# A change to a kernel

A Trainium2 kernel in raw Bass. Each change is traced through the code before it is run; then its result is given, and at the end why.

## The inputs

From the reference program:

~~~python
D_MODEL = 1024
BATCH = 1
SEQ = 256
DEPTH = 2
D_MIX = D_MODEL
N_MIXERS = 4
D_GROUP = D_MIX // N_MIXERS
MLA_HEADS = 4
MLA_Q_RANK = D_MODEL // 4
MLA_KV_RANK = D_MODEL // 8
MLA_NOPE = 64
MLA_ROPE = 32
MLA_V = D_GROUP // MLA_HEADS
ROPE_THETA = 10000.0
CONV_WIDTH = 3
CONV_CH = D_GROUP
POOL_WINDOWS = (2, 4, 8, 16)
POOL_GROUPS = len(POOL_WINDOWS)
POOL_CH = D_GROUP // POOL_GROUPS
SWA_HEADS = 4
SWA_KV_HEADS = 2
SWA_HEAD_DIM = D_GROUP // SWA_HEADS
SWA_WINDOW = 128
BLOCK = 128
D_FF = -(-8 * D_MODEL // (3 * 256)) * 256
RMS_EPS = 1e-6
IN_SPLITS = (MLA_Q_RANK, MLA_KV_RANK, MLA_ROPE,
             CONV_CH, CONV_CH, CONV_CH,
             D_GROUP,
             SWA_HEADS * SWA_HEAD_DIM,
             SWA_KV_HEADS * SWA_HEAD_DIM,
             SWA_KV_HEADS * SWA_HEAD_DIM)
D_IN = sum(IN_SPLITS)
CHUNK = 64
SSD_HEAD_DIM = 64
SSD_WIDTH = D_MODEL // 2
SSD_HEADS = SSD_WIDTH // SSD_HEAD_DIM
SSD_GROUPS = 2
SSD_HPG = SSD_HEADS // SSD_GROUPS
TOP_K = 2
def setup_inputs(seed=0):
    out = dict(first_inputs(seed))
    for name, value in second_inputs(seed + 1).items():
        if name != "x":
            out[name + "_2"] = value
    return out
def setup_inputs(seed=0):
    import zlib
    import numpy as np
    out = dict(_drawn_inputs(seed))
    spreads = {}
    factors = {'ssd_conv_b_2': 4.088,
     'ssd_norm_g_2': 4.958,
     'rwkv_w2_2': 4.193,
     'rwkv_a0_2': 4.867,
     'rwkv_ln_g_2': 22.036,
     'rwkv_ln_b_2': 8.0,
     'gla_b_a_2': 5.821,
     'gla_norm_g_2': 8.0,
     'moe_b_rg_2': 22.44,
     'moe_b_re_2': 5.044}
    for name, (base, spread) in spreads.items():
        noise = np.random.default_rng([zlib.crc32(name.encode()), seed]).standard_normal(out[name].shape)
        drawn = base * np.exp(spread * noise) if base else spread * noise
        out[name] = jnp.asarray(drawn.astype(out[name].dtype))
    for name, factor in factors.items():
        out[name] = (out[name] * factor).astype(out[name].dtype)
    return out
~~~

## The kernel

This version passes the check below. Parts that the changes do not touch are left out, as marked.

~~~python
from contextlib import ExitStack
import numpy as np
import concourse.bass as bass
from concourse import mybir
F32 = mybir.dt.float32
F32R = mybir.dt.float32r
BF16 = mybir.dt.bfloat16
ALU = mybir.AluOpType
ACT = mybir.ActivationFunctionType
AX = mybir.AxisListType
P = 128
D = 1024
S = 256
DT = D // P
SB = S // P
DEPTH = 2
RMS_EPS = 1e-6
LN_EPS = 1e-5
NEG = -1.0e30
HEADS = 4
# ... lines 21 to 30 left out
C = 32
# ... lines 32 to 43 left out
ALPHA = float((2 * DEPTH) ** 0.25)
# ... lines 45 to 89 left out
        self.eng, self.sem, self.n = eng, sem, 0
    def link(self, ins):
        self.n += 1
        ins.then_inc(self.sem, 1)
        self.eng.wait_ge(self.sem, self.n)
class Stage:
# ... lines 96 to 109 left out
    def sem(self, name):
        s = self.ctx.enter_context(self.nc.semaphore(f"{self.name}_{name}"))
        self.sems.append(s)
        return s
    def sb(self, name, shape, dt=F32, **kw):
        return self.ctx.enter_context(self.nc.sbuf_tensor(f"{self.name}_{name}", shape, dt, **kw))
    def ps(self, name, shape, dt=F32):
        return self.ctx.enter_context(self.nc.psum_tensor(f"{self.name}_{name}", shape, dt))
def bc(ap, n, axis):
    ap = ap.unsqueeze(axis)
    return ap.broadcast_to([n if i == axis else d for i, d in enumerate(ap.shape)])
def norm_engines(k, st, x, out, gain, eps, bias=None, tag="n", sq=None, tmp=None, psum=None):
    ln = bias is not None
    if sq is None:
        sq = st.sb(tag + "_sq", [P, DT, S]) if ln or out is x else out
    if tmp is None:
        tmp = [st.sb(tag + "_" + n, [P, S]) for n in ("lnv", "rstd", "mean")[:3 if ln else 2]]
    lnv, rstd, mean = tmp if ln else (*tmp, None)
    if psum is None:
        psum = st.ps(tag + "_ps", [P, 2, 512])
    folded = st.sem(tag + "_folded")
    centered = st.sem(tag + "_centered")
    scaled = st.sem(tag + "_scaled")
    squares = st.sem(tag + "_squares")
    sums = st.sem(tag + "_sums")
    rstd_ready = st.sem(tag + "_rstd_ready")
    ln_done = st.sem(tag + "_ln_done")
    normed = st.sem(tag + "_normed")
    src = out if ln else x
    extra = 1 if ln else 0
    def vector(dve, ch, between=None, early=None, free=None):
# ... lines 141 to 194 left out
def two_norms_engines(k, st, x, first_gain, gain, bias, sq, sq2, small, tmp, psum):
    lnv, rstd, mean = tmp
    small_set, squared, folded, centered, squares, sums, ln_done, rstd_ready, scaled, normed = [
# ... lines 198 to 246 left out
    def __init__(self, st, tag, sizes, slots, split_slots=2):
# ... lines 248 to 254 left out
        self.split = st.sem(tag + "_split")
# ... lines 256 to 280 left out
def product3(pe, out, stationary, moving, n, split=None):
    (sh, sl), (mh, ml) = stationary, moving
    for kk in range(n):
        if split is not None:
            pe.wait_ge(split, kk + 1)
        pe.matmul(out, sh(kk), mh(kk), start=kk == 0, stop=False)
        pe.matmul(out, sh(kk), ml(kk), start=False, stop=False)
        ins = pe.matmul(out, sl(kk), mh(kk), start=False, stop=kk == n - 1)
# ... lines 289 to 294 left out
        self.split = st.sem(tag + "_split")
# ... lines 296 to 312 left out
class Kit:
    def __init__(self, nc, ctx):
# ... lines 315 to 320 left out
        self.ln = ctx.enter_context(nc.sbuf_tensor("ln_gains", [P, DEPTH + 1, 2 * DT], F32))
        self.gains_loaded = ctx.enter_context(nc.semaphore("gains_loaded"))
        self.constants_set = ctx.enter_context(nc.semaphore("constants_set"))
        self.eps = {RMS_EPS: self.eps_sb[:, 0:1], LN_EPS: self.eps_sb[:, 1:2], 64e-5: self.eps_sb[:, 2:3],
                    1e-12: self.eps_sb[:, 3:4], 1.0: self.eps_sb[:, 4:5], RMS_EPS * LN_EPS: self.eps_sb[:, 5:6]}
    def c(self, name):
        at, n = CONST[name]
        if at >= N_KEPT:
            return self.const1[:, at - N_KEPT:at - N_KEPT + n]
        return self.const[:, at:at + n]
# ... lines 331 to 339 left out
def ffn_order():
    order = []
# ... lines 342 to 356 left out
        self.split = self.sem("split")
# ... lines 358 to 390 left out
        self.vecs = self.sb("vecs", [P, DEPTH, N_V1])
# ... lines 392 to 394 left out
        self.sq = self.sb("sq", [P, DT, S])
        self.lnv = self.sb("lnv", [P, S])
        self.rstd = self.sb("rstd", [P, S])
# ... lines 398 to 401 left out
def load_first(sp, k, f, ring, a):
# ... lines 403 to 408 left out
    early = 2 * P
# ... lines 410 to 419 left out
class PreNorm:
# ... lines 421 to 423 left out
        self.split = st.sem("x_split")
        self.squares = st.sem("squares")
        self.sums = st.sem("sums")
        self.ln_done = st.sem("ln_done")
        self.rstd_ready = st.sem("rstd_ready")
# ... lines 429 to 439 left out
    def scale(self, act):
        act.wait_ge(self.sums, 1)
        if self.first:
            act.wait_ge(self.k.constants_set, 7)
        act.activation(self.f.lnv[:], self.bank[:, 0:S], ACT.Ln, bias=self.k.eps[RMS_EPS], scale=1.0 / D)\
            .then_inc(self.ln_done, 1)
        act.wait_ge(self.ln_done, 1)
        act.activation(self.f.rstd[:], self.f.lnv[:], ACT.Exp, scale=-0.5).then_inc(self.rstd_ready, 1)
    def rest(self, dve):
        if self.first:
            dve.wait_ge(self.f.vec_loaded, 16)
        for t in range(DT):
# ... lines 452 to 454 left out
            dve.scalar_tensor_tensor(self.f.low[:, t], self.k.x[:, t], self.gain[:, t:t + 1], self.f.high[:, t],
                                     ALU.mult, ALU.subtract).then_inc(self.split, 1)
    def sum(self, pe):
        if self.first:
            pe.wait_ge(self.f.ones_loaded, 16)
        for t in range(DT):
            pe.wait_ge(self.squares, t + 1)
            ins = pe.matmul(self.bank[:, 0:S], self.k.c("ones"), self.f.sq[:, t], start=t == 0, stop=t == DT - 1)
        ins.then_inc(self.sums, 1)
# ... lines 464 to 467 left out
def one_tile(pe, out, w, f, split=None):
    for kk in range(DT):
        if split is not None:
            pe.wait_ge(split, kk + 1)
        pe.matmul(out, w[0][:, kk], f.high[:, kk], start=kk == 0, stop=False)
        pe.matmul(out, w[0][:, kk], f.low[:, kk], start=False, stop=False)
        ins = pe.matmul(out, w[1][:, kk], f.high[:, kk], start=False, stop=kk == DT - 1)
    return ins
def wide_tile(pe, bank, w, f, split=None):
    out = bank.rearrange("p (a s) -> p a s", a=2)
    for kk in range(DT):
        if split is not None:
            pe.wait_ge(split, kk + 1)
        if kk < DT - 1:
            pe.matmul(out, w[0][:, kk], f.both[:, :, kk], start=kk == 0, stop=False)
        ins = pe.matmul(out[:, 0], w[1][:, kk], f.high[:, kk], start=False, stop=False)
# ... lines 484 to 487 left out
def stage_mix1(nc, k, f, ring, zero, L, a):
    with Stage(nc, f"mix{L}") as st:
        base = L * N_LAYER1
        first = L == 0
        vecs = f.vecs[:, L]
# ... lines 493 to 521 left out
        rot, sq, ct = prob[:, 0], f.sq, s16[:, :, 16:]
        ps = st.ps("ps", [P, 8, 512])
# ... lines 524 to 541 left out
        with nc.Block() as block:
# ... lines 543 to 551 left out
            def _(gp):
# ... lines 553 to 568 left out
                gp.tensor_tensor(pooled[:], pooled[:], up[:, :, 16:], ALU.subtract).then_inc(pool_ready, 1)
# ... lines 570 to 581 left out
            def _(dve):
                ch = Chain(dve, dve_step)
                def evacuate(j):
                    dve.wait_ge(ring.used, base + 2 * j + 2)
                    if j == 0:
                        dve.wait_ge(norm.rstd_ready, 1)
                    dve.tensor_tensor(proj[:, 2 * j:2 * j + 2], ps[:, j % 2].rearrange("p (a s) -> p a s", a=2),
                                      bc(f.rstd[:], 2, 1), ALU.mult).then_inc(evac, 1)
                def soften(u):
                    mla, blk = units[u]
                    n, pr = P * (blk + 1), prob[:, u % 2]
                    if mla:
                        bias = bc(k.c("mla")[:, 2 * P - n:], HEADS, 1)
                    else:
                        bias = k.c("swa").rearrange("p (h c) -> p h c", h=HEADS)[:, :, 2 * P - n:]
# ... lines 597 to 599 left out
                    dve.scalar_tensor_tensor(pr[:, :, 0:n], scores_of(u)[:, :, 0:n], MLA_SCALE if mla else SWA_SCALE,
                                             bias, ALU.mult, ALU.add).then_inc(scores_read, 1)
# ... lines 602 to 617 left out
                def group(i):
# ... lines 619 to 624 left out
                    for j in range(2):
                        t = 2 * G_ORDER1[i] + j
                        dve.wait_ge(g_rounded, 2 * i + j + 1)
                        dve.tensor_tensor(low[:, j], y[:, t], high[:, j], ALU.subtract).then_inc(g_split, 1)
# ... lines 629 to 706 left out
            def _(act):
# ... lines 708 to 729 left out
                def square(i, ready, n):
                    act.wait_ge(ready, n)
                    t = 2 * G_ORDER1[i]
                    act.activation(sq[:, t:t + 2], y[:, t:t + 2], ACT.Square).then_inc(g_squares, 1)
                def group(i):
# ... lines 735 to 738 left out
                    act.activation(g_rstd[:, i], g_lnv[:, i], ACT.Exp, scale=-0.5).then_inc(g_rstd_ready, 1)
# ... lines 740 to 765 left out
                act.activation(g_rstd[:, 0:2], g_lnv[:, 0:2], ACT.Exp, scale=-0.5).then_inc(latent_rstd, 1)
# ... lines 767 to 811 left out
            def _(pe):
                def project(n):
# ... lines 814 to 816 left out
                    one_tile(pe, ps[:, (n // 2) % 2, (n % 2) * S:(n % 2 + 1) * S], ring.tiles(base + n), f,
                             norm.split if n == 0 else None).then_inc(ring.used, 1)
# ... lines 819 to 871 left out
                def output(j):
                    n = base + N_PROJ1 + j
                    ring.ready(pe, n)
                    pe.wait_ge(g_split, j + 1)
                    high, low = split_y(j // 2)
                    w = ring.tiles(n)
                    for m in range(DT):
                        ins = three_products(pe, ps[:, m // 2, (m % 2) * S:(m % 2 + 1) * S], w, m,
                                             high[:, j % 2], low[:, j % 2], j == DT - 1 and m % 2 == 1)
                        if j == DT - 1 and m in (1, 3, 5):
                            ins.then_inc(out_done, 1)
                    ins.then_inc(ring.used, 1)
# ... lines 884 to 888 left out
                pe.wait_ge(norm.ln_done, 1)
                for t in range(2):
                    pe.matmul(psX[:, 0:S], k.c("ones"), sq[:, t], start=t == 0, stop=t == 1)
                pe.matmul(psX[:, S:2 * S], k.c("ones"), sq[:, 2], start=True, stop=True).then_inc(latent_sums, 1)
# ... lines 893 to 953 left out
def stage_ffn1(nc, k, f, ring, zero, L):
    with Stage(nc, f"ffn{L}") as st:
        base = L * N_LAYER1 + N_MIX1
        order = ffn_order()
# ... lines 958 to 961 left out
        ps = st.ps("ps", [P, 8, 512])
# ... lines 963 to 965 left out
        scaled, sig_ready, act_ready, dve_step = st.sem("scaled"), st.sem("sig_ready"), st.sem("act_ready"), st.sem("dve_step")
        a_rounded, a_split, down_done, added = st.sem("a_rounded"), st.sem("a_split"), st.sem("down_done"), st.sem("added")
        pair = lambda i: ps[:, 4 + 2 * (i % 2):6 + 2 * (i % 2)]
        with nc.Block() as block:
# ... lines 970 to 973 left out
            def _(dve):
# ... lines 975 to 978 left out
                for n, (what, i) in enumerate(order):
                    if what == "up":
# ... lines 981 to 985 left out
                        if i == 0:
                            dve.wait_ge(norm.rstd_ready, 1)
                        dve.tensor_tensor(gu[:, i % 2], gu[:, i % 2], bc(f.rstd[:], 2, 1), ALU.mult).then_inc(scaled, 1)
                    if n < len(order) - LATE:
                        ring.rest(dve, base + n + AHEAD)
                    if what == "up":
                        dve.wait_ge(sig_ready, i + 1)
                        dve.wait_ge(scaled, i + 1)
# ... lines 994 to 996 left out
                        dve.tensor_tensor(act_low[:, i], sig[:, i % 2], act_high[:, i], ALU.subtract).then_inc(a_split, 1)
                for b in range(4):
                    if b < 3:
                        dve.wait_ge(down_done, b + 1)
                    else:
                        dve.wait_ge(ring.used, base + len(order))
# ... lines 1003 to 1005 left out
            def _(act):
# ... lines 1007 to 1010 left out
                for n, (what, i) in enumerate(order):
# ... lines 1012 to 1019 left out
                    if what == "up":
                        act.wait_ge(scaled, i + 1)
# ... lines 1022 to 1027 left out
            def _(pe):
                clear_banks(pe, ps, zero)
                for n, (what, i) in enumerate(order):
# ... lines 1031 to 1039 left out
                    else:
                        if what == "gate" and i >= 2:
                            pe.wait_ge(summed, i - 1)
                        if what == "up" and i == 1:
                            pe.wait_ge(norm.ln_done, 1)
# ... lines 1045 to 1048 left out
def stage_norm(nc, k, name, gain, bias, eps, store=None):
    with Stage(nc, name) as st:
        stored = st.sem("stored")
        dve_step = st.sem("dve_step")
        n_vec, n_act, n_pe, normed = norm_engines(k, st, k.x, k.x, gain, eps, bias)
        with nc.Block() as block:
            @block.sync
            def _(sp):
                if store is not None:
                    half = DT // 2
                    for i in range(2):
                        sp.wait_ge(normed, half * (i + 1))
# ... lines 1061 to 1074 left out
class Units:
    def __init__(self, st, tag, sizes, slots, split_slots, plain):
# ... lines 1077 to 1084 left out
        self.split = st.sem(tag + "_split")
        self.used = st.sem(tag + "_used")
    def load(self, sp, i, src):
        last = i - self.slots
        if 0 <= last < self.plain:
            sp.wait_ge(self.used, last + 1)
        elif last >= self.plain:
            sp.wait_ge(self.split, last - self.plain + 1)
# ... lines 1093 to 1104 left out
    def rest(self, dve, i):
# ... lines 1106 to 1108 left out
        dve.tensor_tensor(self.low[:, i % self.n2, 0:self.sizes[i]], self.raw_of(i),
                          self.high[:, i % self.n2, 0:self.sizes[i]], ALU.subtract).then_inc(self.split, 1)
# ... lines 1111 to 1114 left out
    def ready(self, pe, i):
        if i < self.plain:
            self.landed(pe, i)
        else:
            pe.wait_ge(self.split, i - self.plain + 1)
# ... lines 1120 to 1123 left out
def stage_mix2(nc, k, L, w_dram, v_dram, lr_dram, wa2_dram, vecs, b, y):
    with Stage(nc, f"mixers{L}") as st:
# ... lines 1126 to 1131 left out
        ps = st.ps("ps", [P, 8, 512])
# ... lines 1133 to 1138 left out
        rstd = st.sb("rstd", [P, 2, S])
        gcum = st.sb("gcum", [P, S])
        en = st.sb("en", [P, S])
        wa, gg, cum, ex, kk, t1, t2, rk, rw_F, tok, mN, mX, mM, lnv, x1, x2 = [b.mixers[n] for n in (
# ... lines 1143 to 1150 left out
        Rp, yy, sq = rk, t2, kk
# ... lines 1152 to 1155 left out
        (lact_ready, kksq_ready, low_done, kknorm_ready, sig_ready, gate_copied, sums_ready,
# ... lines 1157 to 1159 left out
         bonus_done, vb_ready, sq_ready, var_done, rstd_ready) = [st.sem(n) for n in (
# ... lines 1161 to 1168 left out
        if L == 0:
            n_vec, n_act, n_pe, normed = two_norms_engines(
                k, st, k.x, k.fin_g, gb[:, 0:DT], gb[:, DT:2 * DT], y, rw_F[:].rearrange("p (t s) -> p t s", t=DT),
                en[:, 0:P], (x1, x2, gcum), ps)
        else:
            n_vec, n_act, n_pe, normed = norm_engines(k, st, k.x, k.x, gb[:, 0:DT], LN_EPS, gb[:, DT:2 * DT], sq=y,
                                                      tmp=(x1, x2, gcum), psum=ps)
# ... lines 1176 to 1200 left out
        with nc.Block() as block:
# ... lines 1202 to 1214 left out
            def _(dve):
                ch = Chain(dve, dve_step)
                def shift(u):
# ... lines 1218 to 1254 left out
                def after(u):
                    if u in (LOW, K0, R1):
                        shift(u)
                    elif u == K1:
# ... lines 1259 to 1266 left out
                        dve.tensor_tensor(t2[:], cum[:], wa[:, 0:2], ALU.subtract).then_inc(sums_ready, 1)
# ... lines 1268 to 1282 left out
                    elif u == V0:
# ... lines 1284 to 1287 left out
                        dve.tensor_tensor(mX[:], mN[:, 0, 1], bc(k.c("id64"), U, 1), ALU.add).then_inc(x_ready, 1)
# ... lines 1289 to 1328 left out
                    elif u == X0:
                        dve.wait_ge(qe_done, 1)
                        dve.tensor_tensor(Q, ps[:, 0:4, 0:NP * 64].rearrange("p j (n c) -> p j n c", n=NP),
                                          bc(bc(k.c("id64"), NP, 1), CPB, 1), ALU.add).then_inc(q_ready, 1)
                        ends = by_chunk(ex[:, 0])[:, :, :, C - 1]
                        dve.tensor_tensor(EE, ps[:, 0:4, NP * 64:2 * NP * 64].rearrange("p j (n c) -> p j n c", n=NP),
                                          bc(ends, 64, 3), ALU.mult).then_inc(e_ready, 1)
# ... lines 1336 to 1361 left out
                    elif u == X0 + 5:
# ... lines 1363 to 1366 left out
                        dve.tensor_tensor(yy[:, :, C:], yy[:, :, C:], psI[:, :, C:], ALU.add).then_inc(yy_ready, 1)
                    elif u == TOKA:
                        convolve((2, 3))
                    elif u == TOKB:
# ... lines 1371 to 1374 left out
                        dve.tensor_tensor(b.tmp[:], b.tmp[:], b.dt[:], ALU.max).then_inc(dt_pre, 1)
                    elif u == Z0:
                        dve.wait_ge(vb_ready, 3)
                        dve.wait_ge(rstd_ready, 1)
# ... lines 1379 to 1409 left out
            def _(act):
# ... lines 1411 to 1419 left out
                def after(u):
# ... lines 1421 to 1425 left out
                    elif u == K0:
                        act.wait_ge(low_done, 1)
                        for t in range(4):
                            ins = act.activation(wa[:, t], ps[:, t // 2, (t % 2) * S:(t % 2 + 1) * S], ACT.Sigmoid,
                                                 bias=vec("w0" if t < 2 else "a0", t % 2))
# ... lines 1431 to 1434 left out
                    elif u == K1:
                        act.wait_ge(sums_ready, 1)
                        act.activation(ex[:, 2], t2[:], ACT.Exp, scale=-RATE).then_inc(exps_ready, 1)
                        act.activation(ex[:, 1], cum[:], ACT.Exp, scale=RATE).then_inc(exps_ready, 1)
                        act.activation(ex[:, 0], cum[:], ACT.Exp, scale=-RATE).then_inc(exps_ready, 1)
                    elif u == R0:
                        act.wait_ge(low_done, 2)
                        ch.link(act.activation(flat(lnv[:]), ps[:, 3], ACT.Ln, bias=k.eps[1e-12]))
                        act.activation(rstd[:], lnv[:], ACT.Exp, scale=-0.5).then_inc(kknorm_ready, 1)
# ... lines 1444 to 1455 left out
                    elif u == GK:
# ... lines 1457 to 1459 left out
                        act.activation(x2[:], x2[:], ACT.Ln, bias=k.eps[1.0]).then_inc(ln_ready, 1)
# ... lines 1461 to 1464 left out
                    elif u == GG1:
# ... lines 1466 to 1469 left out
                        act.activation(en[:], gcum[:], ACT.Exp, scale=-1.0).then_inc(g_exps_ready, 1)
# ... lines 1471 to 1477 left out
                    elif u == TOKA:
                        act.wait_ge(centred, 1)
                        act.activation(flat(sq[:]), ps[:, 2], ACT.Square).then_inc(sq_ready, 1)
                    elif u == TOKB:
                        act.wait_ge(var_done, 1)
                        ch.link(act.activation(flat(lnv[:]), ps[:, 3], ACT.Ln, bias=k.eps[64e-5], scale=1.0 / 64))
                        act.activation(rstd[:], lnv[:], ACT.Exp, scale=-0.5).then_inc(rstd_ready, 1)
                        act.wait_ge(dt_pre, 1)
                        ch.link(act.activation(b.tmp[:], b.tmp[:], ACT.Exp, scale=-1.0))
                        act.activation(b.tmp[:], b.tmp[:], ACT.Ln, bias=k.eps[1.0]).then_inc(dt_exp, 1)
# ... lines 1488 to 1510 left out
            def _(pe):
# ... lines 1512 to 1540 left out
                def squares(j):
# ... lines 1542 to 1624 left out
                def after(u):
# ... lines 1626 to 1691 left out
                    elif u == TOKA:
                        pe.wait_ge(yy_ready, 1)
                        heads64(2, yy, k.c("centre64")).then_inc(centred, 1)
                    elif u == TOKB:
                        pe.wait_ge(sq_ready, 1)
                        heads64(3, sq, ones64).then_inc(var_done, 1)
# ... lines 1698 to 1706 left out
                for u in range(N_UNITS):
                    w.ready(pe, u)
                    if u == N_PLAIN:
                        pe.wait_ge(xs.split, DT)
# ... lines 1711 to 1721 left out
                    else:
# ... lines 1723 to 1725 left out
                        for kc in range(DT):
                            if u == 0:
                                pe.wait_ge(normed, kc + 1)
# ... lines 1729 to 1735 left out
def stage_ssd_gla_output(nc, k, L, vecs, b, y, w_dram, ew):
    with Stage(nc, f"ssd_gla{L}") as st:
        cx, dt, dta, qt, kt, el = b.cx, b.dt, b.dta, b.qt, b.kt, b.el
        (G, xd, cb, E, M, sq, lnv, rstd, ktok, sT, EE, St, o, g_sq, g_lnv, g_rstd) = [b.output[n] for n in (
            "G xd cb E M sq lnv rstd ktok sT EE St o g_sq g_lnv g_rstd").split()]
        psA = st.ps("psA", [P, 2, 512])
        psD = st.ps("psD", [P, 2, 512])
        ps = st.ps("ps", [P, 4, 512])
        w_out = st.sb("w_out", [P, 4, 2, DT, P])
# ... lines 1745 to 1750 stand in the diff
             "xd_ready decay_done E_ready M_ready y_done squares sums rstd_ready").split()]
        (k_done, k_copied, score_done, score_masked, e_done, states_ready, o_done, o_copied, g_squares, g_sums,
         g_rstd_ready) = [st.sem(n) for n in (
             "k_done k_copied score_done score_masked e_done states_ready o_done o_copied g_squares g_sums "
             "g_rstd_ready").split()]
        vec = lambda n, i=0: vecs[:, V2[n][0] + i:V2[n][0] + i + 1]
        vecn = lambda n: vecs[:, V2[n][0]:V2[n][0] + V2[n][1]]
        vtok = b.tokm[:, :, 8:8 + 256]
        flat = lambda a: a.rearrange("p a s -> p (a s)")
        psYt = psA[:].rearrange("p b (t s) -> p (b t) s", t=2)
        yh = y[:, 0:4]
        with nc.Block() as block:
            @block.sync
            def _(sp):
# ... lines 1765 to 1778 left out
                sp.wait_ge(sums, 1)
# ... lines 1780 to 1783 left out
            def _(dve):
# ... lines 1785 to 1802 left out
                dve.tensor_tensor(sT[:], ps[:, 0:4, 0:SB * P].rearrange("p h (b c) -> p h b c", b=SB),
                                  bc(bc(k.c("cu_incl"), SB, 1), HEADS, 1), ALU.mult).then_inc(score_masked, 1)
                dve.wait_ge(xT_done, 1)
                for blk in range(SB):
                    dve.tensor_tensor(xd[:, blk], psA[:, blk].rearrange("p (h c) -> p h c", h=8),
                                      bc(dt[:, blk], 64, 2), ALU.mult).then_inc(xd_ready, 1)
# ... lines 1809 to 1838 left out
                dve.tensor_tensor(sq[:], yh, yh, ALU.mult).then_inc(squares, 1)
# ... lines 1840 to 1842 left out
                ch.link(ins)
                dve.tensor_tensor(y[:, 6:8], o[:], b.g_sg[:], ALU.mult).then_inc(gla_ready, 1)
                dve.wait_ge(rstd_ready, 1)
                for t in range(4):
                    dve.scalar_tensor_tensor(y[:, t], y[:, t], vec("ssd_norm", t), rstd[:, t // 2], ALU.mult, ALU.mult)\
                        .then_inc(ssd_ready, 1)
# ... lines 1849 to 1855 stand in the diff
                def decay_exp(h):
                    act.wait_ge(decay_done, h + 1)
                    if h >= 2:
                        act.wait_ge(M_ready, h - 1)
                    act.activation(E[:, h % 2], psD[:, h % 2, 0:3 * P], ACT.Exp).then_inc(E_ready, 1)
                act.wait_ge(k_done, 1)
# ... lines 1862 to 1866 left out
                decay_exp(6)
                decay_exp(7)
                act.wait_ge(g_sums, 1)
                ch.link(act.activation(flat(g_lnv[:]), ps[:, 2], ACT.Ln, bias=k.eps[RMS_EPS], scale=1.0 / 64))
                act.activation(g_rstd[:], g_lnv[:], ACT.Exp, scale=-0.5).then_inc(g_rstd_ready, 1)
# ... lines 1872 to 1877 stand in the diff
                    pe.wait_ge(G_ready, 2 * h + 2)
                    if h >= 2:
                        pe.wait_ge(E_ready, h - 1)
                    d = psD[:, h % 2]
                    le3 = k.c("le3")
# ... lines 1883 to 1944 left out
                def output(kcs, pairs=range(4), first=False, last=False):
                    for i in pairs:
                        for m in range(2):
                            for kc in kcs:
                                ins = pe.matmul(acc[i][:, m * S:(m + 1) * S], w_out[:, i, m, kc], y[:, kc],
                                                start=first and m == 0 and kc == kcs[0], stop=last and m == 1 and kc == kcs[-1])
                        if last:
                            ins.then_inc(out_done, 1)
                pe.wait_ge(w_loaded, 64)
                pe.wait_ge(E_ready, 8)
                output(RWKV, range(2), first=True)
                pe.wait_ge(squares, 1)
                for g in range(2):
                    for t in range(2):
                        ins = pe.matmul(ps[:, 3, g * S:(g + 1) * S], k.c("ones"), sq[:, 2 * g + t],
                                        start=t == 0, stop=t == 1)
                ins.then_inc(sums, 1)
                output(RWKV, range(2, 4), first=True)
# ... lines 1963 to 1969 stand in the diff
    b = Buffers()
    b.vecs, b.mixers, b.output = vecs, {}, {}
    with ExitStack() as shared:
        def sb(name, shape, into=shared):
            return into.enter_context(nc.sbuf_tensor(f"{name}_{L}", shape, F32))
        def room(name, n, mixers, output):
            for tag, into, buffers in (("mixers", b.mixers, mixers), ("ssd_gla", b.output, output)):
# ... lines 1977 to 2007 left out
def more_buffers(nc, ctx, L, b):
    def sb(name, shape):
        return ctx.enter_context(nc.sbuf_tensor(f"{name}_{L}", shape, F32))
    b.y = sb("y2", [P, DT, S])
    b.dt, b.dta, b.tmp = [sb(n, [P, SB, 8]) for n in ("dt2", "dta2", "tmp2")]
# ... lines 2013 to 2015 left out
def make_routes(nc, ctx):
    m = Routes()
    def sb(name, shape, dt=F32):
        return ctx.enter_context(nc.sbuf_tensor(name, shape, dt))
# ... lines 2020 to 2022 left out
    m.sums = sb("pass_sums", [P, 2, N_EXP])
# ... lines 2024 to 2026 left out
TAIL = 5
# ... lines 2028 to 2031 left out
class ExpertWeights(Stage):
    def __init__(self, nc, L, first, second, down, b):
        super().__init__(nc, f"weights{L}")
        self.L, self.gate_up, self.down = L, (first, second), down
        self.gu = [self.sb("gu0", [P, DT, 2, EFF], side="right")] + b.gu
        self.d = [self.sb("d0", [P, 4, D], side="right")] + b.d
# ... lines 2038 to 2042 left out
                     w[bass.ds(at, 1)].rearrange("a p (k g n) -> (a p) k g n", k=DT // 2, g=2))\
            .then_inc(loaded[place][half], 16)
    def load_gate_up(self, sp, at, place, loaded):
        for half in range(2):
            self.load_half(sp, at, place, loaded, half)
# ... lines 2048 to 2077 stand in the diff
                 "w_loaded w_cleared consts_ready dve_step wg_ready cb_done cb_copied xT_done logits_read lgT_ready lg_done "
                 "hi_ready mid_ready less_hi gexp_pre gexp_ready eexp_pre eexp_ready assigned ranked").split()]
        b0 = V2["b_route"][0]
        G4, OH, GX, GE = range(4)
        x4 = ps[:].rearrange("p (b q) n -> p b (q n)", b=SB)
        psg = psr[:, 2 * P:2 * P + SB * N_ROUTE].rearrange("p (b c) -> p b c", b=SB)
        with nc.Block() as block:
            @block.sync
            def _(sp):
                sp.dma_start(w[:, :, 0:N_ROUTE], w_dram[bass.ds(L, 1)].rearrange("a p (k c) -> (a p) k c", k=DT)).then_inc(w_loaded, 16)
            @block.vector
            def _(dve):
                ch = Chain(dve, dve_step)
                link = ch.link
                def one_hot(dst, key, x, mx, n):
                    link(dve.tensor_tensor(key, x, bc(mx, n, 2), ALU.is_equal))
                    link(dve.tensor_tensor(key, key, bc(k.c("rank")[:, 0:n], SB, 1), ALU.mult))
                    link(dve.reduce_max(one[:, 11], key, AX.X))
                    link(dve.tensor_tensor(dst, key, bc(one[:, 11], n, 2), ALU.is_equal))
                def constants():
                    dve.tensor_scalar(minus[:], k.c("ident"), -1.0, None, ALU.mult)
                    dve.tensor_copy(lt[:], k.c("lt"))
                    dve.tensor_copy(ones[:], k.c("ones")).then_inc(consts_ready, 1)
                def scaled_weights():
                    dve.wait_ge(w_loaded, 16)
# ... lines 2103 to 2109 stand in the diff
                gl = lg[:, :, 0:N_GROUPS]
                link(dve.reduce_max(one[:, 0], gl, AX.X))
                one_hot(grp[:, OH], grp[:, G4], gl, one[:, 0], N_GROUPS)
                dve.tensor_tensor(grp[:, GX], gl, bc(one[:, 0], N_GROUPS, 2), ALU.subtract).then_inc(gexp_pre, 1)
                link(dve.tensor_tensor(sel[:].rearrange("p b e g -> p b g e"),
                                       lg[:, :, N_GROUPS:].rearrange("p b (g e) -> p b g e", g=N_GROUPS),
                                       bc(grp[:, OH], EPG, 3), ALU.mult))
# ... lines 2117 to 2122 left out
                dve.tensor_tensor(one[:, 3], one[:, 2], one[:, 1], ALU.subtract).then_inc(eexp_pre, 1)
# ... lines 2124 to 2155 left out
                link(dve.tensor_tensor_scan(m.sums[:, 0], k.c("ones")[:, 0:N_EXP], row[:, 1], 0.0, ALU.mult, ALU.add))
                dve.tensor_tensor(m.sums[:, 1], m.sums[:, 0], row[:, 1], ALU.subtract)
                dve.tensor_copy(m.n_over[:], m.sums[:, 0, N_EXP - 1:N_EXP])
                dve.wait_ge(mid_ready, SB)
                dve.tensor_tensor(m.parts[:, 2, 1], x4[:, 1], m.parts[:, 1, 1], ALU.subtract)
            @block.scalar
            def _(act):
# ... lines 2163 to 2169 stand in the diff
                act.wait_ge(gexp_pre, 1)
                act.activation(grp[:, GE], grp[:, GX], ACT.Exp).then_inc(gexp_ready, 1)
                act.wait_ge(eexp_pre, 1)
                act.activation(one[:, 6], one[:, 3], ACT.Exp).then_inc(eexp_ready, 1)
                for blk in range(SB):
# ... lines 2175 to 2177 left out
            def _(pe):
                def bias_sums():
                    pe.wait_ge(w_loaded, 16)
                    pe.wait_ge(w_cleared, 1)
                    for kk in range(DT):
# ... lines 2183 to 2203 stand in the diff
                pe.wait_ge(lgT_ready, 1)
                for blk in range(SB):
                    ins = pe.matmul(psg[:, blk], lgT[:, blk * P:(blk + 1) * P], ident, start=False, stop=blk == SB - 1)
                ins.then_inc(lg_done, 1)
                transposed(0, xT_done)
# ... lines 2209 to 2213 left out
                pe.matmul(psr[:, 0:N_EXP], lt[:], A[:, 0], start=True, stop=True)
                pe.matmul(psr[:, N_EXP:2 * N_EXP], lt[:], A[:, 1], start=True, stop=False)
                pe.matmul(psr[:, N_EXP:2 * N_EXP], ones[:], A[:, 0], start=False, stop=True)
                pe.matmul(psr[:, 2 * N_EXP:3 * N_EXP], ones[:], A[:, 0], start=True, stop=False)
                pe.matmul(psr[:, 2 * N_EXP:3 * N_EXP], ones[:], A[:, 1], start=False, stop=True).then_inc(ranked, 1)
# ... lines 2219 to 2248 left out
def stage_experts(nc, k, L, m, ew, first, n, name, base_scale, step_at=0):
    with Stage(nc, name) as st:
# ... lines 2251 to 2286 left out
        with nc.Block() as block:
            @block.sync
            def _(sp):
# ... lines 2290 to 2295 left out
                def load(e, par, gu, d, is_first, is_last):
# ... lines 2297 to 2308 left out
                    last = isinstance(e, int) and e >= n - TAIL
# ... lines 2310 to 2367 left out
            def _(act):
# ... lines 2369 to 2371 left out
                def step(e, par, gu, d, is_first, is_last):
# ... lines 2373 to 2387 left out
                    act.activation(yc_high[:], psD[:], ACT.Copy, scale=slot_gate[:, par:par + 1]).then_inc(yc_rounded, 1)
# ... lines 2389 to 2457 left out
def program(nc, a, out):
    with ExitStack() as whole:
# ... lines 2460 to 2465 left out
        vecs = whole.enter_context(nc.sbuf_tensor("vecs2", [P, N_V2], F32))
        m = make_routes(nc, whole)
        for L in range(DEPTH):
            with ExitStack() as layer:
                b = make_buffers(nc, layer, L, vecs)
                layer.enter_context(b.places)
                with ExitStack() as mixers:
                    more_buffers(nc, mixers, L, b)
                    stage_mix2(nc, k, L, a["w_in2"], a["vec2"], a["lr2"], a["wa2"], vecs, b, b.y)
# ... lines 2475 to 2481 stand in the diff
                    stage_plan(nc, k, L, m)
                    with nc.Fori(0, N_OVER) as i:
                        stage_experts(nc, k, L, m, ew, N_EXP, 1, f"further{L}", 1.0, i)
                        nc.all_engine_barrier()
                with nc.Else():
                    for eng in (nc.sync, nc.vector, nc.scalar, nc.tensor, nc.gpsimd):
                        eng.drain()
        stage_norm(nc, k, "last_norm", k.ln[:, DEPTH, 0:DT], k.ln[:, DEPTH, DT:2 * DT], LN_EPS, out)
# ... lines 2490 to 2493 left out
def tiles_kc(w, cols):
    L, K, _ = w.shape
# ... lines 2496 to 2509 left out
    L = DEPTH
# ... lines 2511 to 2535 left out
    L, E = DEPTH, N_EXP
# ... lines 2537 to 2546 left out
    L = DEPTH
# ... lines 2548 to 2562 left out
        "w_out": tiles_kc(i["w_out"], [r(P * m, P * m + P) for m in range(DT)]),
        "w_route": tiles_kc(route, [r(0, N_ROUTE)]),
# ... lines 2565 to 2586 left out
~~~

## The check

Each version is built for the chip and then run in the instruction-level simulator with its race detector on. The run must end, and the outputs must be finite and agree with the reference within bounds. A version can fail by a data race, a semaphore race, a deadlock, NaN or inf, wrong values, a read of memory that it has not written, or a refusal by the build. The simulator fills memory that was never written with NaN and refuses most reads of bytes that still belong to an earlier tile.

## Change 1, to the kernel above

~~~diff
--- before.py
+++ after.py
@@ -1745,6 +1745,9 @@
         RWKV, GLA, SSD = (4, 5), (6, 7), (0, 1, 2, 3)
         w_loaded, gla_ready, ssd_ready, out_done = [st.sem(n) for n in "w_loaded gla_ready ssd_ready out_done".split()]
         acc = [ps[:, 0], ps[:, 1], psD[:, 0], psD[:, 1]]
+        early = w_out[:, 0].rearrange("p m k c -> p (m k c)").rearrange("p (t s) -> p t s", t=DT)
+        b.fold, b.part_mean, b.part_sq = early[:, 0:2], early[:, 2], early[:, 4:8]
+        folded, part_sum, part_centred = [st.sem(n) for n in "folded part_sum part_centred".split()]
         (dve_step, act_step, G_ready, cb_done, cb_masked, xT_done,
          xd_ready, decay_done, E_ready, M_ready, y_done, squares, sums, rstd_ready) = [st.sem(n) for n in (
              "dve_step act_step G_ready cb_done cb_masked xT_done "
@@ -1849,7 +1852,18 @@
                 for i in range(4):
                     dve.wait_ge(out_done, i + 1)
                     xm = k.x[:, 2 * i:2 * i + 2].rearrange("p a s -> p (a s)")
-                    dve.scalar_tensor_tensor(xm, xm, ALPHA, acc[i], ALU.mult, ALU.add)
+                    ch.link(dve.scalar_tensor_tensor(xm, xm, ALPHA, acc[i], ALU.mult, ALU.add))
+                    if i == 1:
+                        dve.tensor_tensor(b.fold, k.x[:, 0:2], k.x[:, 2:4], ALU.add).then_inc(folded, 1)
+                    elif i == 2:
+                        dve.wait_ge(part_sum, 1)
+                        dve.tensor_scalar(b.part_mean, psA[:, 0, 0:S], 1.0 / (D // 2), None, ALU.mult).then_inc(folded, 1)
+                        ch.link(dve.tensor_tensor(b.fold, b.fold, k.x[:, 4:6], ALU.add))
+                        dve.wait_ge(folded, 2)
+                        dve.tensor_tensor(k.x[:, 0:4], k.x[:, 0:4], bc(b.part_mean, 4, 1), ALU.subtract)\
+                            .then_inc(part_centred, 1)
+                    elif i == 3:
+                        dve.tensor_tensor(b.fold, b.fold, k.x[:, 6:8], ALU.add)
             @block.scalar
             def _(act):
                 ch = Chain(act, act_step)
@@ -1872,6 +1886,8 @@
                 act.wait_ge(sums, 1)
                 ch.link(act.activation(flat(lnv[:]), ps[:, 3], ACT.Ln, bias=k.eps[RMS_EPS], scale=1.0 / 256))
                 act.activation(rstd[:], lnv[:], ACT.Exp, scale=-0.5).then_inc(rstd_ready, 1)
+                act.wait_ge(part_centred, 1)
+                act.activation(b.part_sq, k.x[:, 0:4], ACT.Square)
             @block.tensor
             def _(pe):
                 def decay(h):
@@ -1963,7 +1979,12 @@
                 pe.wait_ge(gla_ready, 1)
                 output(GLA)
                 pe.wait_ge(ssd_ready, 4)
-                output(SSD, last=True)
+                output(SSD, range(3), last=True)
+                pe.wait_ge(folded, 1)
+                for t in range(2):
+                    ins = pe.matmul(psA[:, 0, 0:S], k.c("ones"), b.fold[:, t], start=t == 0, stop=t == 1)
+                ins.then_inc(part_sum, 1)
+                output(SSD, range(3, 4), last=True)
 class Buffers:
     pass
 def make_buffers(nc, ctx, L, vecs):
@@ -2048,30 +2069,35 @@
     def load_down(self, sp, at, place, loaded, into=None):
         sp.dma_start((self.d[place] if into is None else into)[:], self.down[bass.ds(at, 1)].rearrange("a p (t n) -> (a p) t n", t=4))\
             .then_inc(loaded[place], 16)
-def stage_route(nc, k, L, vecs, w_dram, m, ew):
+def stage_route(nc, k, L, vecs, w_dram, m, ew, b):
     with Stage(nc, f"route{L}") as st:
         C = 64
-        w = st.sb("w", [P, DT, C])
-        wg = st.sb("wg", [P, DT, C])
+        n_tmp = [st.sb("n_" + n, [P, S]) for n in ("lnv", "rstd")]
         lgT = st.sb("lgT", [C, S])
         cb = st.sb("cb", [C, P])
-        minus, lt, ones = [st.sb(n, [P, P], BF16) for n in ("minus", "lt", "ones")]
         lg = st.sb("lg", [P, SB, N_ROUTE])
-        sq = st.sb("sq", [P, DT, S])
         one = st.sb("one", [P, 12, SB])
         grp = st.sb("grp", [P, 4, SB, N_GROUPS])
         sel = st.sb("sel", [P, SB, EPG, N_GROUPS])
         e8 = st.sb("e8", [P, 8, SB, EPG])
         A = st.sb("A", [P, SB, N_EXP], BF16)
         row = st.sb("row", [P, 5, N_EXP])
+        w = st.sb("w", [P, DT, C])
+        wg = st.sb("wg", [P, DT, C])
+        minus, lt, ones = [st.sb(n, [P, P], BF16) for n in ("minus", "lt", "ones")]
+        sq = st.sb("sq", [P, DT, S])
         ps = st.ps("ps", [P, 4, 512])
         psl = st.ps("psl", [P, 512])
         psr = st.ps("psr", [P, 512])
         g1, b1 = V2["ln1_g"][0], V2["ln1_b"][0]
-        n_tmp = [st.sb("n_" + n, [P, S]) for n in ("lnv", "rstd", "mean")]
+        n_tmp.append(st.sb("n_mean", [P, S]))
         rstd = n_tmp[1]
-        n_vec, n_act, n_pe, normed = norm_engines(k, st, k.x, k.x, vecs[:, g1:g1 + DT], LN_EPS, vecs[:, b1:b1 + DT], sq=sq,
-                                                  tmp=n_tmp)
+        order = (4, 5, 6, 7, 0, 1, 2, 3)
+        lnv, mean = n_tmp[0], n_tmp[2]
+        n_ps = st.ps("n_ps", [P, 2, 512])
+        shift_sq, shift = sq[:, 0], sq[:, 1]
+        sums, centred, shift_ready, squares, ln_done, rstd_ready, scaled, normed = [st.sem(n) for n in (
+            "sums centred shift_ready squares ln_done rstd_ready scaled normed").split()]
         (w_loaded, w_cleared, consts_ready, dve_step, wg_ready, cb_done, cb_copied, xT_done, logits_read, lgT_ready, lg_done,
          hi_ready, mid_ready, less_hi, gexp_pre, gexp_ready, eexp_pre, eexp_ready, assigned, ranked) = [
              st.sem(n) for n in (
@@ -2103,7 +2129,22 @@
                     dve.wait_ge(w_cleared, 1)
                     dve.tensor_tensor(wg[:], w[:], bc(vecs[:, g1:g1 + DT], C, 2), ALU.mult).then_inc(wg_ready, 1)
                 dve.memset(w[:, :, N_ROUTE:], 0.0).then_inc(w_cleared, 1)
-                n_vec(dve, ch, scaled_weights, constants, logits_read)
+                constants()
+                dve.wait_ge(sums, 1)
+                link(dve.tensor_scalar(mean[:], n_ps[:, 0, 0:S], 1.0 / D, None, ALU.mult))
+                for t in order[:4]:
+                    dve.tensor_tensor(k.x[:, t], k.x[:, t], mean[:], ALU.subtract).then_inc(centred, 1)
+                dve.tensor_tensor(shift, mean[:], b.part_mean, ALU.subtract).then_inc(shift_ready, 1)
+                scaled_weights()
+                dve.wait_ge(shift_ready, 1)
+                for t in order[4:]:
+                    dve.tensor_tensor(k.x[:, t], k.x[:, t], shift, ALU.subtract).then_inc(centred, 1)
+                dve.wait_ge(centred, DT)
+                dve.wait_ge(rstd_ready, 1)
+                for n, t in enumerate(order):
+                    dve.wait_ge(logits_read, n + 1)
+                    dve.scalar_tensor_tensor(k.x[:, t], k.x[:, t], vecs[:, g1 + t:g1 + t + 1], rstd[:], ALU.mult, ALU.mult)\
+                        .then_inc(scaled, 1)
                 dve.tensor_tensor(lgT[:], psl[0:C, 0:S], rstd[0:C], ALU.mult).then_inc(lgT_ready, 1)
                 dve.wait_ge(lg_done, 1)
                 link(dve.tensor_tensor(lg[:], psg, bc(vecs[:, b0:b0 + N_ROUTE], SB, 1), ALU.add))
@@ -2163,7 +2204,20 @@
                 def copy_cb():
                     act.wait_ge(cb_done, 1)
                     act.activation(cb[:], psl[0:C, S:S + P], ACT.Copy).then_inc(cb_copied, 1)
-                n_act(act, copy_cb)
+                act.preload_act_table_set("natural_log_exp_and_others")
+                for n, t in enumerate(order[:4]):
+                    act.wait_ge(centred, n + 1)
+                    act.activation(sq[:, t], k.x[:, t], ACT.Square).then_inc(squares, 1)
+                act.wait_ge(shift_ready, 1)
+                act.activation(shift_sq, shift, ACT.Square, scale=2.0).then_inc(squares, 1)
+                act.wait_ge(sums, 2)
+                act.activation(lnv[:], n_ps[:, 1, 0:S], ACT.Ln, bias=k.eps[LN_EPS], scale=1.0 / D).then_inc(ln_done, 1)
+                act.wait_ge(ln_done, 1)
+                act.activation(rstd[:], lnv[:], ACT.Exp, scale=-0.5).then_inc(rstd_ready, 1)
+                copy_cb()
+                for n, t in enumerate(order):
+                    act.wait_ge(scaled, n + 1)
+                    act.activation(k.x[:, t], k.x[:, t], ACT.Identity, bias=vecs[:, b1 + t:b1 + t + 1]).then_inc(normed, 1)
                 for blk in range(SB):
                     act.wait_ge(xT_done, blk + 1)
                     act.activation(m.parts[:, 0, blk], x4[:, blk], ACT.Copy).then_inc(hi_ready, 1)
@@ -2183,21 +2237,31 @@
                         ins = pe.matmul(psl[0:C, S:S + P], w[:, kk], bc(vecs[:, b1 + kk], P, 1), start=kk == 0, stop=kk == DT - 1)
                     ins.then_inc(cb_done, 1)
                 def transposed(blk, done, parts=()):
-                    for q in range(2):
+                    for q in (1, 0):
                         for t in range(4 * q, 4 * q + 4):
                             if blk == 0 and not parts:
-                                pe.wait_ge(normed, t + 1)
+                                pe.wait_ge(normed, order.index(t) + 1)
                             ins = pe.matmul(ps[:, 2 * blk + q, t % 4 * P:(t % 4 + 1) * P], k.x[:, t, blk * P:(blk + 1) * P],
                                             k.c("ident"), start=t % 4 == 0, stop=t % 4 == 3 and not parts)
                         for i in parts:
                             ins = pe.matmul(ps[:, 2 * blk + q], minus[:], m.parts[:, i, blk, 512 * q:512 * (q + 1)],
                                             start=False, stop=i == parts[-1])
                     ins.then_inc(done, 1)
-                n_pe(pe, bias_sums)
+                for t in range(2):
+                    ins = pe.matmul(n_ps[:, 0, 0:S], k.c("ones"), b.fold[:, t], start=t == 0, stop=t == 1)
+                ins.then_inc(sums, 1)
+                for t in range(4):
+                    pe.matmul(n_ps[:, 1, 0:S], k.c("ones"), b.part_sq[:, t], start=t == 0, stop=False)
+                for n, tile in enumerate([sq[:, t] for t in order[:4]] + [shift_sq]):
+                    pe.wait_ge(squares, n + 1)
+                    ins = pe.matmul(n_ps[:, 1, 0:S], k.c("ones"), tile, start=False, stop=n == 4)
+                ins.then_inc(sums, 1)
+                bias_sums()
                 pe.wait_ge(wg_ready, 1)
                 pe.wait_ge(cb_copied, 1)
-                for kk in range(DT):
-                    pe.matmul(psl[0:C, 0:S], wg[:, kk], k.x[:, kk], start=kk == 0, stop=kk == DT - 1).then_inc(logits_read, 1)
+                for n, kk in enumerate(order):
+                    pe.wait_ge(centred, n + 1)
+                    pe.matmul(psl[0:C, 0:S], wg[:, kk], k.x[:, kk], start=n == 0, stop=n == DT - 1).then_inc(logits_read, 1)
                 ident = k.c("ident")[0:C, 0:N_ROUTE]
                 for blk in range(SB):
                     pe.matmul(psg[:, blk], cb[:], ident, start=blk == 0, stop=False)
@@ -2475,7 +2539,7 @@
                     ew = layer.enter_context(ExpertWeights(nc, L, a["moe_gate"], a["moe_up"], a["moe_down"], b))
                     stage_ssd_gla_output(nc, k, L, vecs, b, b.y, a["w_out"], ew)
                 layer.enter_context(Parts(nc, L, m))
-                stage_route(nc, k, L, vecs, a["w_route"], m, ew)
+                stage_route(nc, k, L, vecs, a["w_route"], m, ew, b)
                 n_over = nc.values_load(m.n_over[0:1, 0:1], min_val=0, max_val=N_OVER)
                 stage_experts(nc, k, L, m, ew, 0, N_EXP, f"experts{L}", ALPHA)
                 with nc.If(n_over > 0):
~~~

### Trace

1. Inventory, in the diff's order.
- ssd_gla names: `early` views `w_out[:, 0]` as 8 tiles of 256 columns. `fold` is tiles 0-1, `part_mean` is tile 2, `part_sq` is tiles 4-7. Semaphores `folded`, `part_sum`, `part_centred` are new.
- ssd_gla DVE: the residual is linked; partial sum, partial mean and centring of `k.x[:, 0:4]` are added.
- ssd_gla ACT: a Square into `part_sq`.
- ssd_gla PE: the last output splits into pairs 0-2 and pair 3, with a two-matmul sum in `psA[:, 0]` between.
- route allocation: reordered; `n_ps` takes two banks; eight semaphores replace `norm_engines`.
- route DVE, ACT and PE: the norm is written inline, tiles in order 4..7, 0..3; `transposed` visits q = 1, 0.
- program: `b` is passed to `stage_route`.

2. View size. `w_out` is F32 `[P, 4, 2, DT, P]`, so `w_out[:, 0]` holds 2*8*128 = 2048 elements, which is 8 tiles of 256. In bytes, fold is 0-2047, part_mean 2048-3071, part_sq 4096-8191. The groupings divide exactly.

3. Is `w_out[:, 0]` still being read when fold is written? `output` reads `w_out[:, i, m, kc]`, so slice 0 belongs to pair 0. DVE writes fold at i = 1 after `dve.wait_ge(out_done, i + 1)`, value 2, raised by pair 1's last matmul. Pair 0 precedes it, and matmuls complete in program order per the Trainium skill's TensorE page. The weight DMAs are complete too, by `pe.wait_ge(w_loaded, 64)`.

4. DVE tail by hand. i=0: x[0:2] is updated and linked. i=1: x[2:4] is linked, fold = x[0:2]+x[2:4], folded = 1. i=2: x[4:6] is linked and DVE waits `part_sum`. PE raises that after `pe.wait_ge(folded, 1)`, so the fold write and PE's fold reads both precede the second fold add. part_mean raises folded to 2; the fold add is linked; `dve.wait_ge(folded, 2)` closes the read of part_mean. Then x[0:4] is centred. i=3: x[6:8] is linked, then folded in; the previous fold write was linked at i=2. No same-engine read lacks a completion wait.

5. Could the split hang? PE issues pairs 0, 1, 2 before waiting on folded. DVE needs only out_done 2 to raise it. DVE then needs out_done 3 and part_sum; PE needs nothing further and issues pair 3. There is no cycle. PE's folded wait of 1 cannot be met by the second increment, since that follows part_sum.

6. Banks there. The partial sum lands in `psA[:, 0]`. Its scan outputs, through `psYt`, feed y, which is complete before `ssd_ready` reaches 4; the printed DVE reads of psA lie earlier on that queue. Some psA readers are in lines left out. While DVE reads psA bank 0, PE writes pair 3 in `psD[:, 1]`; while DVE reads acc[2] in `psD[:, 0]`, PE writes psA. The banks differ.

7. ACT waits `part_centred`, then reads x[0:4]. DVE afterwards writes only x[6:8] and fold, disjoint from both operands. part_sq lies in pair 0's weights, already finished with. Its last write has no increment, so its visibility to PE in the route rests on the end of the block. The block exit is not printed. The earlier code's final residual instruction likewise carried no increment, yet the route read k.x, so the stage boundary orders at least DVE; nothing printed sets ACT apart.

8. Do fold, part_mean and part_sq survive into the route? They are bytes of a freed tensor. On leaving, `more_buffers` is released too, so `Parts` and the route start lower. That release was y2 at 8192 bytes, three small tensors at 64 bytes each (192), and one or more lines left out. w_out began at least 8384 bytes up.
The new order puts lnv, rstd, lgT, cb and the small tables first: 1024+1024+1024+512 bytes plus tables. Then come w, wg, the bf16 constants, sq and mean. What is written before the reads finish is w (DMA and memset), the constants, mean, wg, sq tiles 4-7, shift and shift_sq; all were moved behind the small group. lnv is written after sums 2 and `shift_ready`, so after fold, part_sq and part_mean have been read; rstd, cb, lgT and the tables come later still.
Indices up to `m.parts[:, 2, 1]` suggest 3*2*1024 bf16, 12288 bytes, if Parts holds just that. The small group would then carry the route's start of w to about 17-18 KiB, against an early end of 16576 bytes plus the omitted allocation. The exact sum cannot be formed; this is the open risk.

9. Are early writes to Parts possible? The printed first write of m.parts is ACT's Copy after xT_done, long after the sums. Lines of the route's other blocks are left out.

10. Arithmetic. fold was taken before centring, so its final value sums all eight original tiles; /1024 gives the mean. The first half holds x-p with p the mean over 512 features, so subtracting shift = mean-p finishes it. Its squares about the mean are sum((x-p)^2) + 512*shift^2, the cross term vanishing. `scale=2.0` gives 4*shift^2, and ones over 128 partitions give 512*shift^2. The factor is right.

11. Route DVE. mean is linked; tiles 4-7 raise centred to 4; shift follows; `dve.wait_ge(shift_ready, 1)` precedes its use on tiles 0-3, centred 5-8. The mean reader and the scaling are covered by `centred` at DT and `rstd_ready`. Scaling trip n waits `logits_read` n+1: trip 0 scales tile 4 after PE's first read, trip 3 tile 7, trip 7 tile 3. ACT's squares of tiles 4-7 finished before rstd through squares, then sums 2.

12. Route PE. sums 1 is from `n_ps` bank 0, read by DVE while PE accumulates in bank 1. Four part_sq matmuls start the group, and five more with waits squares 1..5 end it: sq[4], sq[5], sq[6], sq[7], shift_sq. start is set only at t=0 and stop at n=4. PSUM totals 4+1+1+2 = 8 banks.

13. Could copy_cb deadlock, now after rstd? PE raises sums 2 before `bias_sums()`, ACT needs only that, then cb_done. DVE raises wg_ready before waiting for rstd. PE then gets wg_ready and cb_copied and runs the logits. Every wait has a prior producer. In psl, ACT's read is finished by `pe.wait_ge(cb_copied, 1)`, and DVE's lgT read follows logits_read 8.

14. Transposes. For q=1, waits are normed 1..4 for tiles 4-7; for q=0, 5..8 for tiles 0-3, matching ACT's order. Each q has its own bank and its own start at t%4 == 0. The increment on q=0's last matmul covers q=1, which ran earlier. Constants are written once by DVE up front, with consts_ready still raised.

15. Weighing. Synchronisation, values and banks close on the printed lines. The riskiest new access is PE reading `b.fold` and `b.part_sq` after w_out is freed. The reordered allocation, with lnv first and `n_mean` appended last, together with ACT's waits on shift_ready and sums 2, is what keeps the bytes of `b.part_sq`; the distance to w depends on a hidden size. A data race there would be the alternative; the forecast is a pass.

Verdict before the run: it passes the check (chance of passing: 77 in 100).

### Result

The version passed the check. It also gave the right result on a Trainium2 chip.

## Why change 1 passed

A near version read memory that it had not written, or went out of bounds:

~~~text
RuntimeError: Attempt to read data for sbuf tensor ssd_gla0_w_out (id: 165) accessed memory that's potentially conflicting with
  - route0_w (line 115, 
~~~

From that version to this one:

~~~diff
--- before.py
+++ after.py
@@ -2073,11 +2073,8 @@
     with Stage(nc, f"route{L}") as st:
         C = 64
-        w = st.sb("w", [P, DT, C])
-        wg = st.sb("wg", [P, DT, C])
+        n_tmp = [st.sb("n_" + n, [P, S]) for n in ("lnv", "rstd")]
         lgT = st.sb("lgT", [C, S])
         cb = st.sb("cb", [C, P])
-        minus, lt, ones = [st.sb(n, [P, P], BF16) for n in ("minus", "lt", "ones")]
         lg = st.sb("lg", [P, SB, N_ROUTE])
-        sq = st.sb("sq", [P, DT, S])
         one = st.sb("one", [P, 12, SB])
         grp = st.sb("grp", [P, 4, SB, N_GROUPS])
@@ -2086,9 +2083,13 @@
         A = st.sb("A", [P, SB, N_EXP], BF16)
         row = st.sb("row", [P, 5, N_EXP])
+        w = st.sb("w", [P, DT, C])
+        wg = st.sb("wg", [P, DT, C])
+        minus, lt, ones = [st.sb(n, [P, P], BF16) for n in ("minus", "lt", "ones")]
+        sq = st.sb("sq", [P, DT, S])
         ps = st.ps("ps", [P, 4, 512])
         psl = st.ps("psl", [P, 512])
         psr = st.ps("psr", [P, 512])
         g1, b1 = V2["ln1_g"][0], V2["ln1_b"][0]
-        n_tmp = [st.sb("n_" + n, [P, S]) for n in ("lnv", "rstd", "mean")]
+        n_tmp.append(st.sb("n_mean", [P, S]))
         rstd = n_tmp[1]
         order = (4, 5, 6, 7, 0, 1, 2, 3)
~~~

The easiest place to break is the hand-over in a freed tensor. `b.fold`, `b.part_mean` and `b.part_sq` are views of `w_out[:, 0]`, and `stage_route` reads them after `w_out` is released.

The near version allocated `w` first in the route. `w` is written at the start by `dve.memset(w[:, :, N_ROUTE:], 0.0)` and by the load into `w[:, :, 0:N_ROUTE]`. The message says a read of `ssd_gla0_w_out` touched memory conflicting with `route0_w`; which of the three views was read is not named.

This version puts `n_lnv`, `n_rstd`, `lgT`, `cb` and the routing tables first, and moves `w`, `wg`, the bf16 constants and `sq` behind them, with `n_mean` last. Of the front tensors, the earliest printed write is to `lnv`. It follows `act.wait_ge(shift_ready, 1)` and `act.wait_ge(sums, 2)`. The first shows that `part_mean` was read; the second, raised behind all the fold and `part_sq` matmuls, shows that those were read.

The rule comes from the message and the check: most reads are refused once another tensor has written those bytes. The exact addresses rest on allocations left out. The chip run also gave the right result.

The trace in hindsight. Step 8 decided it: it listed which route tensors are written before the old bytes are read, and why `lnv` comes late enough.

Step 15 is false in "A data race there would be the alternative": the near version's overlap was reported as a read of conflicting memory, not as a race. Step 8 is loose in "all were moved behind the small group": `mean` was already allocated last before the change, and only stays there.

Recounted and correct: 8192 + 192 = 8384 and 8384 + 8192 = 16576 bytes; 4 + 1 + 1 + 2 = 8 banks; 2 squared times 128 = 512.

Steps 6, 7, 8 and 9 rested on left-out lines: earlier readers of `psA`, the block exit, the size of `Parts` and of one omitted allocation, and other route lines. The "17-18 KiB" start of `w` was an estimate. The pass settles for this build that `w` clears the bytes still read, and that the check found no race in the hand-over of `part_sq`.

To carry over. When a stage reads views of a tensor the previous stage has freed, list which new tensors can land on those bytes and when each is first written. The tensors that land on those bytes must be ones whose first write waits for the last reads of them.
